# A change to a kernel

A Trainium2 kernel in raw Bass. Each change is traced through the code before it is run; then its result is given, and at the end why.

## The inputs

From the reference program:

~~~python
D_MODEL = 1024
BATCH = 1
SEQ = 256
DEPTH = 1
CHUNK = 64
N_MEM = 256
SB_HEADS = 8
SB_HEAD_DIM = 64
SB_WIDTH = SB_HEADS * SB_HEAD_DIM
SB_BLOCK = 128
CONV_CH = 256
CONV_WIDTH = 31
SSM_CH = 256
SSM_GROUP = 16
SSM_GROUPS = SSM_CH // SSM_GROUP
SSM_STATE = 64
MIX_WIDTH = SB_WIDTH + CONV_CH + SSM_CH
IN_PROJ = 3 * SB_WIDTH + 2 * CONV_CH + SSM_CH
XA_HEADS = 4
XA_HEAD_DIM = D_MODEL // XA_HEADS
XA_WIDTH = XA_HEADS * XA_HEAD_DIM
FFN_HIDDEN = ((int(math.ceil(8 * D_MODEL / 3)) + 255) // 256) * 256
EPS = 1e-6
DEPTH_2 = 2
GRID_W = 64
QBLOCK = 128
NORM_EPS = 1e-6
ROPE_THETA = 10000.0
NEG_INF = -1e30
MLA_HEADS = 8
MLA_Q_RANK = 384
MLA_KV_RANK = 256
MLA_NOPE = 64
MLA_ROPE = 32
MLA_V = 64
DIL_PAIRS = ((128, 1), (512, 4), (2048, 16))
DIL_HALF = 64
DIL_SLOTS = 4
DIL_GROUPS = len(DIL_PAIRS)
DIL_HEADS = DIL_SLOTS * DIL_GROUPS
DIL_HEAD_DIM = 64
GQA_HEADS = 16
GQA_KV_HEADS = 4
GQA_HEAD_DIM = 64
FFN_HIDDEN_2 = -(-8 * D_MODEL // (3 * 256)) * 256
def setup_inputs(seed=0):
    out = dict(first_inputs(seed))
    for name, value in second_inputs(seed + 1).items():
        if name != "x":
            out[name + "_2"] = value
    return out
def setup_inputs(seed=0):
    import zlib
    import numpy as np
    out = dict(_drawn_inputs(seed))
    spreads = {}
    factors = {'norm_mix_g': 2.799,
     'sb_q_norm_g': 8.0,
     'sb_k_norm_g': 8.0,
     'conv_ln_g': 5.487,
     'conv_ln_b': 5.408,
     'ssm_lam_re': 8.0,
     'branch_norm_g': 3.388,
     'norm_xa_g': 8.0,
     'norm_mem_g': 8.0,
     'xa_q_norm_g': 8.0,
     'xa_k_norm_g': 8.0,
     'norm_ffn_g': 4.391,
     'mix_norm_ab_2': 8.0,
     'mla_q_norm_2': 8.0,
     'mla_kv_norm_2': 8.0,
     'mix_norm_c_2': 8.0,
     'gqa_q_norm_2': 8.0,
     'gqa_k_norm_2': 8.0,
     'ffn_norm_2': 3.854,
     'final_norm_2': 2.837}
    for name, (base, spread) in spreads.items():
        noise = np.random.default_rng([zlib.crc32(name.encode()), seed]).standard_normal(out[name].shape)
        drawn = base * np.exp(spread * noise) if base else spread * noise
        out[name] = __import__('jax').numpy.asarray(drawn.astype(out[name].dtype))
    for name, factor in factors.items():
        out[name] = (out[name] * factor).astype(out[name].dtype)
    return out
~~~

## The kernel

This version passes the check below. Parts that the changes do not touch are left out, as marked.

~~~python
import math
from contextlib import ExitStack
import concourse.bass as bass
from concourse import mybir
F32 = mybir.dt.float32
F32R = mybir.dt.float32r
ALU = mybir.AluOpType
ACT = mybir.ActivationFunctionType
AX = mybir.AxisListType
P = 128
T = 256
TT = T // P
D = 1024
KC = D // P
# ... lines 15 to 18 left out
SLOTS = 3
# ... lines 20 to 28 left out
ROW = {}
_r = 0
for _n, _k in VECTORS:
    ROW[_n] = _r
    _r += _k
ROWS = _r
# ... lines 35 to 39 left out
class Plan:
# ... lines 41 to 45 left out
        self.bank = {}
        self.evac = {}
# ... lines 48 to 59 left out
        self.bank[name, idx] = len(self.ring) % 4 if bank is None else bank
        self.count[engine] += 1
        self.evac[name, idx] = (engine, self.count[engine])
# ... lines 63 to 70 left out
    def ffn(self, f):
# ... lines 72 to 74 left out
        for i in range(CHUNKS):
            for k in ("x0", "x1", "o"):
                self.piece((f"ffn{f}", k, i))
            at = self.tiles + (0 if i == 0 else 4 * i - 1)
# ... lines 79 to 167 left out
def make_stats():
# ... lines 169 to 176 left out
    no, group, at = {}, {}, 0
# ... lines 178 to 187 left out
def constant_table():
# ... lines 189 to 224 left out
    at, where = 0, {}
# ... lines 226 to 229 left out
def build(nc, ins, out, consts, const_at, early_consts):
    plan = make_plan()
    stat_no, group_no = make_stats()
    pieces = plan.pieces
    ctx = ExitStack()
    with ctx:
# ... lines 236 to 239 left out
        bank = [ctx.enter_context(nc.psum_tensor(f"bank{i}", [P, 512], F32)) for i in range(8)]
# ... lines 241 to 252 left out
        col = sb("col", [P, ROWS])
        log_dt = sb("log_dt", [P, 16])
        tap = sb("tap", [P, 62])
        qscale = sb("qscale", [P, 4])
        sq = sb("sq", [P, 2, 512])
        rms = sb("rms", [P, 2, 512])
        hf = sb("hf", [P, 2, 512])
        arena_words = 18944
        arena = sb("arena", [P, arena_words])
        used = [0]
        def room(*shape, at=None):
            if at is not None:
                used[0] = at
            words = math.prod(shape)
            start = used[0]
            used[0] += words
            assert used[0] <= arena_words, used[0]
            v = arena[:, start:start + words]
            if len(shape) == 1:
                return v
            names = "abcd"[:len(shape)]
            return v.rearrange(f"p ({' '.join(names)}) -> p {' '.join(names)}",
                               **{n: s for n, s in zip(names, shape)})
        def const(name, tensor=None, shift=0):
            at, width = const_at[name]
            return (cst if tensor is None else tensor)[:, at - shift:at - shift + width]
        at = const_at["ident"][0]
        ident2, ident32 = cst[:, at:at + 2 * P], const("ident32")
        ident, blocks, negtri, seen = (const(n) for n in ("ident", "blocks", "negtri", "seen"))
        even_group = const("even_group")
        xkn = room(KC, T, at=0)
        xv = room(TT, D)
        after_kv = used[0]
        rot_late = room(2, 4, T, at=KC * T)
        x_tok = room(TT, D, at=0)
        m_tok = room(TT, D)
        rows = room(P, at=after_kv)
        tap_rows = room(P)
        b_nat = room(2, 8, 32, at=after_kv + 8 * T)
        b_raw = room(2, 8, 16)
        c_nat = room(2, 2, 2, 64)
        c_raw = room(2, 2, 64)
        qkn = room(4, 2, T, at=after_kv)
        v_sb = room(TT, 512)
        zt = room(2, 384)
        gate = room(2, T)
        conv_y = room(2, T)
        conv_in = room(2, T + 30)
        u = room(2, T)
        rot_early = room(2, 4, T)
        bT = room(2, 2, P)
        cT = room(2, 8, 32)
        bu = room(2, 2, T)
        prod = [room(2, T) for _ in range(4)]
        conv_diag = room(2, TAPS, 32, at=used[0] - 6 * T)
        used[0] -= 2 * TAPS * 32 - 6 * T
        o_sb = room(4, T)
        pw2 = room(2, T)
        glu = room(2, 512)
        ssm_col = room(24, 8)
        ssm_y = gate
        conv_s, conv_e = rot_early[:, 0, 0:2, :], rot_early[:, 0, 2:4, :]
        ssm_e, ssm_o = rot_early[:, 1, 0:2, :], rot_early[:, 1, 2:4, :]
        conv_o = prod[0]
        rot_tmp = xkn[:, 4:8, :]
        turn = bu.rearrange("p a b t -> p (a b t)")[:, 0:512].rearrange("p (f w s n) -> p f w s n", f=2, w=2, s=8)
# ... lines 319 to 322 left out
        xqn = room(KC, T, at=after_kv)
        probs = room(2, TT, T)
        probsT = room(2, TT, T)
        after_probs = used[0]
        late = room(3378 - early_consts, at=after_probs)
# ... lines 328 to 359 left out
        tok_sums, tok_scale = sb("tok_sums", [P, 2, TT]), sb("tok_scale", [P, 2, TT])
# ... lines 361 to 363 left out
        s_x = [sem(f"x_landed{t}") for t in range(TT)]; s_mem = sem("mem_landed"); s_cst = sem("consts_landed")
        s_ident = sem("identity_landed"); s_mix = sem("mix_gain_landed")
        s_toksq = sem("token_squares_summed"); s_tokln = sem("token_mean_log"); s_tokr = sem("token_scale_ready")
        s_tok = [sem(f"tokens_scaled{t}") for t in range(TT)]
# ... lines 368 to 372 left out
        tile_done = sem("tile_done")
        ev = {"act": sem("tile_evacuated_act"), "dve": sem("tile_evacuated_dve")}
        act_step = sem("act_step"); dve_step = sem("dve_step"); pool_step = sem("pool_step")
        s_tr = sem("transposed"); s_trev = sem("transposes_evacuated")
# ... lines 377 to 387 left out
        s_bc_nat = sem("ssm_matrices_laid"); s_bcT = sem("ssm_matrices_transposed"); s_bc_ev = sem("ssm_matrices_ready")
        s_bu = sem("bu_done"); s_bu_ev = sem("bu_evacuated"); s_bu_free = sem("bu_used")
        s_state = sem("states_ready"); s_yq = sem("ssm_y_done"); s_y = sem("ssm_y_ready")
        s_z = sem("sb_scores"); s_ln = sem("sb_log1p"); s_l = sem("sb_softplus"); s_incl = sem("sb_sums")
# ... lines 392 to 406 left out
        def ring_bank(name, idx):
            return bank[plan.bank[name, idx]]
        def tile_value(name, idx):
            return plan.tile_no[name, idx] + 1
        def evac_wait(eng, name, idx):
            who, n = plan.evac[name, idx]
            eng.wait_ge(ev[who], n)
# ... lines 414 to 416 left out
        at = [0] * SLOTS
# ... lines 418 to 463 left out
        TR_RAW, TR_X, TR_ROWS, TR_MEM = 1, 5, 13, 14
# ... lines 465 to 596 left out
        def _(pool):
            pool.memset(ones[:], 1.0).then_inc(pool_step, 1)
            pool.memset(negones[:], -1.0).then_inc(pool_step, 1)
            pool.memset(eps[:], EPS).then_inc(pool_step, 1)
            pool.memset(conv_in, 0.0).then_inc(pool_step, 1)
            pool.memset(b_nat, 0.0).then_inc(pool_step, 1)
            pool.wait_ge(s_x[1], 16)
            pool.dma_start(m_tok, ins["mem"][0].rearrange("(t p) d -> p t d", p=P)).then_inc(s_mem, 16)
            for k, n in enumerate(("ssm_b_re", "ssm_b_im")):
                pool.dma_start(b_raw[:, k, :, :], ins[n][0].rearrange("(s g) q h -> (g q) s h", g=2)).then_inc(s_bc, 16)
            for k, n in enumerate(("ssm_c_re", "ssm_c_im")):
                pool.dma_start(c_raw[:, k, :, :], ins[n][0].rearrange("(a g) h q -> (g h) a q", a=2)).then_inc(s_bc, 16)
            pool.dma_start(pw2, ins["conv_pw2_w"][0].rearrange("(c p) n -> p c n", p=P)).then_inc(s_wsmall, 16)
            pool.dma_start(glu, ins["ssm_glu_w"][0].rearrange("(c p) n -> p c n", p=P)).then_inc(s_wsmall, 16)
            def add_squares(n):
                at_ = 4 * (n - 2)
                half = (x_sum[:, 0:T], x_sum[:, T:2 * T])
                pool.wait_ge(s_xsq, at_ + 2)
                if n > 2:
# ... lines 616 to 630 left out
        def _(act):
            steps = [0]
            def step(instruction):
                steps[0] += 1
                instruction.then_inc(act_step, 1)
                act.wait_ge(act_step, steps[0])
# ... lines 637 to 644 left out
            def after(name, idx):
                for g, h in plan.ends[name, idx]:
                    if g < len(pieces):
                        split(g, h)
# ... lines 649 to 651 left out
            def evacuate(name, idx, dst, scale=1.0, rows=P, cols=T, first=0, follow=True):
                b = tile_in(name, idx)
                act.activation(dst, b[first:rows, 0:cols], ACT.Copy, scale=scale).then_inc(ev["act"], 1)
                if follow:
                    after(name, idx)
            def squares(stat, number, src, width):
# ... lines 658 to 660 left out
                act.activation(sq[:, n % 2, 0:width], src, ACT.Square).then_inc(s_sq, 1)
            def x_high(n, m):
                g_ = NORM_GAIN[n] + m
                act.wait_ge(s_res, XT[n] + m + 1)
                act.activation(mem_hi[:, m, :], xT[:, m, :], ACT.Copy, scale=col[:, g_:g_ + 1]).then_inc(s_xhi, 1)
            def x_rms_of(n):
# ... lines 667 to 672 left out
                act.activation(r, ss, ACT.Ln, scale=1.0 / D, bias=eps[:, 0:1]).then_inc(s_rms, 1)
                act.wait_ge(s_rms, 2 * k + 1)
                act.activation(x_rms[:], r, ACT.Exp, scale=-0.5).then_inc(s_rms, 1)
            def x_rms_columns(n):
                k = 1 if n == 4 else 2
                act.wait_ge(s_col, k)
                act.activation(x_rms_col[:], bank[3 + 2 * k][:, 0:4].rearrange("p (t k) -> p t k", t=2), ACT.Copy).then_inc(s_colx, 1)
                act.wait_ge(s_colx, k)
            def rms_from(stat, width=T):
# ... lines 682 to 684 left out
                act.activation(r, r, ACT.Ln).then_inc(s_rms, 1)
                act.wait_ge(s_rms, 2 * n + 1)
                act.activation(r, r, ACT.Exp, scale=-0.5).then_inc(s_rms, 1)
            def rms_of(stat, src, count, width=T):
                n = stat_no[stat]
# ... lines 690 to 694 left out
                r = rms[:, n % 2, 0:width]
                act.activation(r, src, ACT.Ln, scale=1.0 / count, bias=eps[:, 0:1]).then_inc(s_rms, 1)
                act.wait_ge(s_rms, 2 * n + 1)
                act.activation(r, r, ACT.Exp, scale=-0.5).then_inc(s_rms, 1)
            def token_scale(which, tok, landed):
                for t in range(TT):
                    act.wait_ge(*landed[t])
                    act.activation((rms, o_sb)[t].rearrange("p a n -> p (a n)"), tok[:, t, :], ACT.Square,
                                   accum_out=tok_sums[:, which, t:t + 1]).then_inc(s_toksq, 1)
                act.wait_ge(s_toksq, 2 * which + 2)
                act.activation(tok_scale[:, which, :], tok_sums[:, which, :], ACT.Ln, scale=1.0 / D, bias=eps[:, 0:1])\
                   .then_inc(s_tokln, 1)
                act.wait_ge(s_tokln, which + 1)
                act.activation(tok_scale[:, which, :], tok_scale[:, which, :], ACT.Exp, scale=-0.5).then_inc(s_tokr, 1)
                act.wait_ge(s_tokr, which + 1)
            def normed_high(which, c):
                hi, gain = (act_hi, mem_hi)[which], (mix_gain, col[:, ROW["norm_mem_g"]:ROW["norm_mem_g"] + KC])[which]
                act.wait_ge(s_tr, (TR_X, TR_MEM)[which] + c + 1)
                act.activation(hi[:, c, :], bank[4 + c % 4][:, (c // 4) * T:(c // 4) * T + T], ACT.Copy,
                               scale=gain[:, c:c + 1]).then_inc(s_nhi, 1)
            act.dma_start(rows[0:KC, :], ins["norm_mix_g"].rearrange("a n -> (a n)").rearrange("(r p) -> r p", p=P)).then_inc(s_mix, 16)
            act.dma_start(cst[:, 0:P], consts[:, 0:P]).then_inc(s_ident, 16)
            act.dma_start(cst[:, P:], consts[:, P:early_consts]).then_inc(s_cst, 16)
            act.dma_start(tap_rows[0:62, :], ins["conv_dw_w"][0].rearrange("j (c p) -> (j c) p", p=P)).then_inc(s_rows, 16)
            act.dma_start(log_dt[:], ins["ssm_log_dt"][0:1, :].to_broadcast([P, 16])).then_inc(s_rows, 16)
            act.preload_act_table_set(LN_EXP_TABLES)
            act.wait_ge(pool_step, 5)
            act.wait_ge(s_tr, 1)
            act.activation(mix_gain[:], bank[4][:, 0:KC], ACT.Copy).then_inc(s_trev, 1)
            token_scale(0, x_tok, [(s_x[t], 16) for t in range(TT)])
            act.activation(sq.rearrange("p a n -> p (a n)"), x_tok[:, 1, :], ACT.Copy, scale=tok_scale[:, 0, 1:2])\
               .then_inc(s_tok[1], 1)
            act.wait_ge(s_trev, 1)
            for h in range(2):
                split(0, h)
                for c in range(4 * h, 4 * h + 4):
                    normed_high(0, c)
# ... lines 732 to 734 left out
            def sigmoid(x, dst):
                step(act.activation(dst, x, ACT.Exp, scale=-1.0))
                step(act.activation(dst, dst, ACT.Ln, bias=1.0))
                return act.activation(dst, dst, ACT.Exp, scale=-1.0)
# ... lines 739 to 744 stand in the diff
            for g in range(2):
                rws = slice(64 * g, 64 * g + 64)
# ... lines 747 to 761 stand in the diff
            act.wait_ge(s_coef, 2)
            act.activation(sin_, angle, ACT.Sin).then_inc(s_angle, 1)
            act.activation(half_sin, angle, ACT.Sin, scale=0.5).then_inc(s_angle, 1)
# ... lines 765 to 777 stand in the diff
                    act.wait_ge(s_rotr, 2)
                if s >= 2:
                    act.wait_ge(s_bu_free, s // 2)
                act.activation(bu[:, s % 2, :, :], bank[bu_bank(s)][:].rearrange("p (r t) -> p r t", r=2), ACT.Copy)\
                   .then_inc(s_bu_ev, 1)
            def qk_squares(j):
                for k, n in enumerate("qk"):
                    b = tile_in(n, j)
                    m = SQ["qk", j]
# ... lines 787 to 795 left out
            def conv_part_out():
                act.wait_ge(s_cv, 2)
                act.activation(conv_part, conv_banks[1][:], ACT.Copy).then_inc(s_cvp, 1)
            def conv_out():
                act.wait_ge(s_cvs, 1)
                for c in range(2):
                    b_ = ROW["conv_dw_b"] + c
                    last = act.activation(conv_y[:, c, :], conv_banks[0][:, c * T:c * T + T], ACT.Identity, bias=col[:, b_:b_ + 1])
                last.then_inc(s_cvy, 1)
            qk_squares(0)
# ... lines 806 to 819 stand in the diff
                if h >= 2:
                    act.wait_ge(s_sbo, h - 1)
                step(act.activation(zt[:, h % 2, :], z, ACT.Abs))
                step(act.activation(zt[:, h % 2, :], zt[:, h % 2, :], ACT.Exp, scale=-1.0))
                act.activation(zt[:, h % 2, :], zt[:, h % 2, :], ACT.Ln, bias=1.0).then_inc(s_ln, 1)
# ... lines 825 to 839 left out
            def side_work(h, slot):
# ... lines 841 to 845 left out
                if (h, slot) == (5, SLOT_B):
                    act.wait_ge(s_conv, CONV_NORMED)
                    sigmoid(conv_y, conv_e).then_inc(s_conv_act, 1)
# ... lines 849 to 861 left out
            for h in range(8):
# ... lines 863 to 867 left out
                act.activation(zt[:, h % 2, :], bank[5 + h % 2][:, 0:384], ACT.Exp).then_inc(s_w, 1)
                kv_tile(2 * h + 1)
                side_work(h, SLOT_B)
                if h % 2:
                    act.wait_ge(s_sbo, h + 1)
                    act.activation(o_sb[:, h // 2, :], bank[7][:, 0:T], ACT.Copy).then_inc(s_sbev, 1)
# ... lines 874 to 888 left out
            def x_squares(n, j):
# ... lines 890 to 894 left out
                act.activation(hf[:, j % 2, :], src, ACT.Square).then_inc(s_xsq, 1)
# ... lines 896 to 921 left out
            def attend(first, count, probs_, probsT_, out_units, started=None, ahead=None):
                for i in range(count + 3):
# ... lines 924 to 927 left out
                    if i < count:
# ... lines 929 to 932 left out
                        for t in range(TT):
                            e = act.activation(probs_[:, a % 2, t, :], score_bank(a)[:, t * T:t * T + T], ACT.Exp,
                                               bias=nmax[:, a, t:t + 1], accum_out=rsum[:, a, t:t + 1])
# ... lines 936 to 948 left out
            def unit_out(act, unit, a):
# ... lines 950 to 952 left out
                act.activation(act_hi[:, tiles[0]:tiles[1], :].rearrange("p c t -> p (c t)"),
                               bank[5 + no % 2][:, 0:width], ACT.Copy).then_inc(s_ohi, 1)
# ... lines 955 to 958 left out
            def feed_forward(f):
                base, tile0 = plan.ffn_piece[f], plan.ffn_tile[f]
                def half(g, h, i, value):
                    slot = g % SLOTS
                    act.wait_ge(s_landed[slot], dma_count[g] + i * (dma_count[g + 3] - dma_count[g]))
                    act.activation(whi[slot][:, h * 1024:h * 1024 + 1024], raw[slot][:, h * 1024:h * 1024 + 1024],
                                   ACT.Copy).then_inc(s_split_hi, 1)
# ... lines 966 to 969 left out
                def hidden_hi(i, j):
                    act.wait_ge(s_ff, 2 * CHUNKS * f + 2 * i + j + 1)
                    act.activation(hid_hi[:, j, :], f_hid[:, j, :], ACT.Copy).then_inc(s_ffhi, 1)
                def chunk(i, first=False, last=False):
                    t = tile0 + 4 * i - 1 if not first else tile0
                    back = 0 if first else 1
                    for j in range(2):
                        e, n = e_hid[:, j, :], 3 * (2 * CHUNKS * f + 2 * i + j)
                        act.wait_ge(s_gate, 2 * CHUNKS * f + 2 * i + j + 1)
                        act.activation(e, gate_hid[:, j, :], ACT.Exp, scale=-1.0).then_inc(s_gate_e, 1)
                        act.wait_ge(s_gate_e, n + 1)
                        act.activation(e, e, ACT.Ln, bias=1.0).then_inc(s_gate_e, 1)
                        act.wait_ge(s_gate_e, n + 2)
                        act.activation(e, e, ACT.Exp, scale=-1.0).then_inc(s_gate_e, 1)
# ... lines 984 to 1015 left out
            def lat_out(i):
                b = tile_in("lat", i)
                act.activation(lat[:, i, :], b[:, 0:T], ACT.Copy).then_inc(ev["act"], 1)
# ... lines 1019 to 1021 left out
            act.wait_ge(ev["act"], plan.evac["lat", 2][1])
# ... lines 1023 to 1027 left out
            act.wait_ge(ev["act"], plan.evac["lat", 4][1])
# ... lines 1029 to 1050 left out
            def mv_out():
                for i in range(2):
                    b = tile_in("mv", i)
                    act.activation(mv[:, i, :], b[:, 0:512], ACT.Copy).then_inc(ev["act"], 1)
# ... lines 1055 to 1060 left out
            def dil_out(k):
                act.wait_ge(s_do, 2 * k + 2)
                act.activation(act_hi[:, 4 + k, :], bank[5 + k][:, 0:T], ACT.Copy).then_inc(s_ohi, 1)
            attend(4, 8, probs, probsT, MLA_UNITS, mv_out, lambda: dil_exp(0))
            for s in range(4):
                for g in range(3):
# ... lines 1067 to 1069 left out
                    act.activation(dprobsT[:, g, :, :], bank[3 + (3 * s + g) % 2][:].rearrange("p (m t) -> p m t", m=TT),
                                   ACT.Copy).then_inc(s_dpte, 1)
# ... lines 1072 to 1091 left out
            def attend_pairs(first, pairs):
                for i in range(pairs + 3):
# ... lines 1094 to 1098 left out
                    for half in range(2):
                        a = first + 2 * i + half
                        if i < pairs:
# ... lines 1102 to 1104 left out
                            for t in range(TT):
                                e = act.activation(gprobs[:, a % 4, t, :], score_bank(a)[:, t * T:t * T + T], ACT.Exp,
                                                   bias=nmax[:, a, t:t + 1], accum_out=rsum[:, a, t:t + 1])
# ... lines 1108 to 1117 left out
                    if i >= 3:
                        c = i - 3
                        act.wait_ge(s_o, first + 2 * c + 2)
                        act.activation(act_hi[:, c, :], bank[6 + c % 2][:, 0:T], ACT.Copy).then_inc(s_ohi, 1)
# ... lines 1122 to 1126 left out
            for t in range(TT):
# ... lines 1128 to 1138 left out
                act.activation(final_scale[:, t, :], final_scale[:, t, :], ACT.Exp, scale=-0.5).then_inc(s_scale, 1)
        @block.vector
        def _(dve):
            steps = [0]
            def step(instruction):
                steps[0] += 1
                instruction.then_inc(dve_step, 1)
                dve.wait_ge(dve_step, steps[0])
# ... lines 1147 to 1154 left out
            def after(name, idx):
                for g, h in plan.ends[name, idx]:
                    if g < len(pieces):
                        split(g, h)
            def scaled(dst, src, gain, stat, at_=0):
                r = rms[:, stat % 2, at_:at_ + T]
                return dve.scalar_tensor_tensor(dst, src, gain, r, ALU.mult, ALU.mult)
            def rms_wait(stat):
                dve.wait_ge(s_rms, 2 * stat_no[stat] + 2)
# ... lines 1164 to 1170 left out
            def normed_low(which, c):
                hi, lo = ((act_hi, act_lo), (mem_hi, mem_lo))[which]
                gain = (mix_gain, col[:, ROW["norm_mem_g"]:ROW["norm_mem_g"] + KC])[which]
                dve.wait_ge(s_nhi, KC * which + c + 1)
                dve.scalar_tensor_tensor(lo[:, c, :], bank[4 + c % 4][:, (c // 4) * T:(c // 4) * T + T], gain[:, c:c + 1],
                                         hi[:, c, :].bitcast(F32), ALU.mult, ALU.subtract).then_inc(s_nlo, 1)
            def raw_out(j):
                dve.wait_ge(s_tr, TR_RAW + j + 1)
# ... lines 1179 to 1181 left out
            dve.wait_ge(s_tokr, 1)
            dve.tensor_scalar(hf.rearrange("p a n -> p (a n)"), x_tok[:, 0, :], tok_scale[:, 0, 0:1], None, ALU.mult)\
               .then_inc(s_tok[0], 1)
            for h in range(2):
                split(0, h)
                for c in range(4 * h, 4 * h + 4):
                    normed_low(0, c)
            raw_out(2)
            raw_out(3)
# ... lines 1191 to 1197 stand in the diff
            (dt_, lrdt, angle, mag, sin_, half_sin, cos_, ar, ai, den, fr, fi, t0, t1, turns, wr, wi) = \
                (ssm_col[:, k, :] for k in range(17))
            lr = col[:, ROW["ssm_lam_re"]:ROW["ssm_lam_re"] + 8]
            li = col[:, ROW["ssm_lam_im"]:ROW["ssm_lam_im"] + 8]
# ... lines 1202 to 1204 left out
            def reduce(x, tmp):
                step(dve.tensor_scalar(tmp, x, 1 / (2 * math.pi), ROUND, ALU.mult, ALU.add))
                step(dve.tensor_scalar(tmp, tmp, -ROUND, None, ALU.add))
                for part in PARTS:
                    step(dve.scalar_tensor_tensor(x, tmp, -part, x, ALU.mult, ALU.add))
# ... lines 1210 to 1214 left out
            step(dve.tensor_scalar(t1, t0, 16.0, None, ALU.mult))
            reduce(t1, turns)
            steps16 = const("steps").unsqueeze(1).to_broadcast([P, 8, 16])
            for w, x in enumerate((t0, t1)):
# ... lines 1219 to 1238 stand in the diff
            step(mul(t1, li, li))
            step(dve.tensor_tensor(den, t0, t1, ALU.add))
# ... lines 1241 to 1245 left out
            step(mul(fr, fr, den))
            step(mul(fi, ai, lr))
# ... lines 1248 to 1257 stand in the diff
            fib = fi.unsqueeze(2).to_broadcast([P, 8, 16])
            for k, (x0, x1, op) in enumerate(((0, 1, ALU.subtract), (1, 0, ALU.add))):
                a, b = (prod[0][:, 0, 128 * i:128 * i + 128].rearrange("p (s h) -> p s h", s=8) for i in range(2))
                step(mul(a, b_raw[:, x0, :, :], frb))
                step(mul(b, b_raw[:, x1, :, :], fib))
                for half in range(2):
                    rws = slice(64 * half, 64 * half + 64)
                    step(dve.tensor_tensor(b_nat[rws, k, :, 16 * half:16 * half + 16], a[rws], b[rws], op))
            for k, sign in enumerate((1.0, -1.0)):
                for parity in range(2):
# ... lines 1268 to 1285 stand in the diff
                tens_c, tens_s = (x[:, 1, states, :].unsqueeze(3).to_broadcast([P, 4, 16, 16]) for x in (turn_cos, turn_sin))
                c, s_ = (rot_[:, k, :, :].rearrange("p a (i j) -> p a i j", i=16) for k in range(2))
                tmp = rot_tmp.rearrange("p a (i j) -> p a i j", i=16)
                mul(c, tens_c, ones_c)
                step(mul(tmp, tens_s, ones_s))
                step(dve.tensor_tensor(c, c, tmp, ALU.subtract))
                mul(s_, tens_s, ones_c)
# ... lines 1293 to 1310 stand in the diff
                dve.wait_ge(s_bu_ev, 2 * q + 2)
                if q % 2 == 0:
                    dve.wait_ge(s_rotr, q // 2 + 1)
                if q:
                    dve.wait_ge(s_yq, q)
                else:
                    dve.wait_ge(s_cv, 2)
                step(mul(prod[0], c, re))
                step(mul(prod[1], s, im))
# ... lines 1320 to 1325 stand in the diff
                    decay = mag[:, 2 * q + k:2 * q + k + 1].to_broadcast([P, T])
                    for pr in (prod[0], prod[2]):
                        step(dve.tensor_tensor_scan(pr[:, k, :], decay, pr[:, k, :], 0.0, ALU.mult, ALU.add))
                step(mul(prod[1], c, prod[0]))
                step(dve.scalar_tensor_tensor(prod[3], s, -1.0, prod[2], ALU.mult, ALU.mult))
                step(mul(prod[0], s, prod[0]))
                mul(prod[2], c, prod[2]).then_inc(s_state, 1)
            def y_out(a):
                dve.wait_ge(s_yq, 2 * a + 2)
                d = ROW["ssm_d"] + a
                dve.scalar_tensor_tensor(ssm_y[:, a, :], u[:, a, :], col[:, d:d + 1], bank[7][:, T:2 * T], ALU.mult, ALU.add)\
                   .then_inc(s_y, 1)
            def sb_softplus(h):
                dve.wait_ge(s_ln, h + 1)
                dve.scalar_tensor_tensor(zt[:, h % 2, :], bank[5 + h % 2][:, 0:384], 0.0, zt[:, h % 2, :],
                                         ALU.max, ALU.add).then_inc(s_l, 1)
# ... lines 1342 to 1348 left out
            def conv_norm():
                rms_wait(("ln", 0))
                for c in range(2):
                    g_ = ROW["conv_ln_g"] + c
                    last = scaled(conv_s[:, c, :], conv_y[:, c, :], col[:, g_:g_ + 1], stat_no["ln", 0])
                step(last)
                for c in range(2):
                    b_ = ROW["conv_ln_b"] + c
                    last = dve.tensor_scalar(conv_y[:, c, :], conv_s[:, c, :], col[:, b_:b_ + 1], None, ALU.add)
                last.then_inc(s_conv, 1)
                dve.wait_ge(s_conv_act, 1)
                mul(conv_s, conv_y, conv_e).then_inc(s_conv, 1)
            def ssm_product():
# ... lines 1362 to 1376 stand in the diff
                    after("xk", 2 * h + 1)
                    rms_wait(("xk", h))
                    if h == 3:
                        dve.wait_ge(s_rotr, 2)
                    for k in range(2):
                        g_ = ROW["xa_k_norm_g"] + k
                        scaled(xkn[:, 2 * h + k, :], ring_bank("xk", 2 * h + k)[:, 0:T], col[:, g_:g_ + 1],
                               stat_no["xk", h]).then_inc(ev["dve"], 1)
# ... lines 1385 to 1393 left out
            for k, src in ((0, conv_o), (1, ssm_o)):
                if k == 0:
                    dve.wait_ge(s_conv_act, 2)
                rms_wait(("branch", k + 1))
# ... lines 1398 to 1408 left out
            rms_wait(("branch", 0))
# ... lines 1410 to 1417 left out
            def x_low(n, m):
                g_ = NORM_GAIN[n] + m
                dve.wait_ge(s_xhi, XT[n] + m + 1)
                dve.scalar_tensor_tensor(mem_lo[:, m, :], xT[:, m, :], col[:, g_:g_ + 1], mem_hi[:, m, :].bitcast(F32),
                                         ALU.mult, ALU.subtract).then_inc(s_xlo, 1)
# ... lines 1423 to 1444 left out
            def xq_scaled(h):
                rms_wait(("xq", h))
                for k in range(2):
                    scaled(xqn[:, 2 * h + k, :], ring_bank("xq", 2 * h + k)[:, 0:T], qscale[:, 1 + k:2 + k],
                           stat_no["xq", h]).then_inc(ev["dve"], 1)
# ... lines 1450 to 1485 left out
            def feed_forward(f, n):
# ... lines 1487 to 1502 left out
                def chunk(i, first=False, last=False):
# ... lines 1504 to 1506 left out
                    if first:
                        dve.wait_ge(s_rms, 2 * stat_no["norm", n - 1] + 2)
# ... lines 1509 to 1549 left out
                for m in range(KC):
                    dve.wait_ge(tile_done, plan.ffn_out[f] + (m | 1) + 1)
# ... lines 1552 to 1631 left out
            for s in range(4):
                for t in range(TT):
# ... lines 1634 to 1636 left out
                    dve.tensor_scalar(d, d, rsum[:, 28 + s, t:t + 1], None, ALU.mult).then_inc(s_dp, 1)
# ... lines 1638 to 1647 left out
            def g_scaled(i):
# ... lines 1649 to 1651 left out
                gain = qscale[:, 3:4] if j < 4 else col[:, ROW["gqa_k_norm_2"]:ROW["gqa_k_norm_2"] + 1]
                rms_wait(("g", j))
                for k in range(2):
                    scaled(gqn[:, j, k, :], ring_bank(name, n0 + k)[:, 0:T], gain, stat_no["g", j], k * T)\
                        .then_inc(ev["dve"], 1)
# ... lines 1657 to 1700 left out
            for t in range(TT):
                dve.wait_ge(s_scale, t + 1)
                for half in range(2):
                    at_ = slice(512 * half, 512 * half + 512)
                    dve.scalar_tensor_tensor(y_tok[:, t, at_], bank[4 + 2 * t + half][:], final_scale[:, t, :],
                                             final_gain[:, at_], ALU.mult, ALU.mult).then_inc(s_fine, 1)
        @block.tensor
        def _(pe):
# ... lines 1709 to 1750 left out
            def x_rms_columns(n):
                pe.wait_ge(s_rms, 2 * stat_no["norm", n] + 2)
# ... lines 1753 to 1785 left out
            def norm_sum(n):
                pe.wait_ge(s_acc, 4 * (n - 2) + 4)
                pe.wait_ge(s_rms, 2 * stat_no["norm", n] - 1)
# ... lines 1789 to 1792 left out
            def token_transposes(tok, which, tiles):
                for t in range(TT):
                    pe.wait_ge(s_tok[t], which + 1)
                for c in tiles:
# ... lines 1797 to 1801 left out
                    last.then_inc(s_tr, 1)
            pe.wait_ge(s_ident, 16)
            pe.wait_ge(s_mix, 16)
            pe.transpose(bank[4][:, 0:KC], rows[0:KC, :], ident[0:KC, 0:KC]).then_inc(s_tr, 1)
            for t in range(TT):
                pe.wait_ge(s_x[t], 16)
                for c in range(KC):
                    last = pe.transpose(bank[c // 2][:, (c % 2) * T + t * P:(c % 2) * T + t * P + P],
                                        x_tok[:, t, c * P:c * P + P], ident)
                    if t == TT - 1 and c % 2:
                        last.then_inc(s_tr, 1)
            pe.wait_ge(s_trev, 1)
            x_scaled = [x.rearrange("p a n -> p (a n)") for x in (hf, sq)]
            token_transposes(x_scaled, 0, range(4))
            pe.wait_ge(pool_step, 5)
            pe.wait_ge(s_raw, 2)
            for c in range(KC):
                if c % 4 == 0:
                    pe.wait_ge(s_split_lo, split_value(0, c // 4))
                pe.wait_ge(s_nlo, c + 1)
                w = [x[:, c, :] for x in weights(("w_in", "u", 0))]
                for i in range(2):
                    last = three(ring_bank("u", i)[:, 0:T], [x[:, P * i:P * i + P] for x in w],
# ... lines 1825 to 1833 left out
            pe.transpose(bank[3][:, T:T + 62], tap_rows[0:62, :], ident[0:62, 0:62]).then_inc(s_tr, 1)
# ... lines 1835 to 1840 left out
            def ssm_matrices():
                pe.wait_ge(s_bc_nat, 1)
                for k in range(2):
                    for a in range(2):
                        pe.transpose(bank[5][:, (2 * k + a) * P:(2 * k + a) * P + P],
                                     b_nat[:, k, 4 * a:4 * a + 4, :].rearrange("p s c -> p (s c)"), ident)
                        last = pe.transpose(bank[6][:, (2 * k + a) * P:(2 * k + a) * P + P],
                                            c_nat[:, k, a, :, :].rearrange("p g q -> p (g q)"), ident)
                last.then_inc(s_bcT, 1)
            def inputs_of(s):
                a, r = s // 4, slice(32 * (s % 4), 32 * (s % 4) + 32)
                if s == 0:
                    pe.wait_ge(s_bc_ev, 2)
                    evac_wait(pe, "u", 1)
                if s == 1:
                    pe.wait_ge(s_cvp, 1)
                b = bank[bu_bank(s)]
                if s >= 3:
                    pe.wait_ge(s_bu_ev, s)
                for k in range(2):
                    last = plain(b[:, k * T:k * T + T], bT[r, k, a, :], u[r, a, :], k == 0, k == 1)
                last.then_inc(s_bu, 1)
# ... lines 1863 to 1874 left out
            def conv_taps(c):
                pe.wait_ge(s_conv_in, 1)
                pe.wait_ge(s_diag, c + 1)
                pe.wait_ge(s_bc_ev, 2)
                for j in range(TAPS):
                    s = j % 2
                    b = conv_banks[s][:, c * T:c * T + T]
                    for i in range(4):
                        r, to = slice(32 * i, 32 * i + 32), 32 * ((i + s) % 4)
                        last = plain(b[to:to + 32, :], conv_diag[r, c, j, :], conv_in[r, c, j:j + T], c == 0 and j < 2, c == 1 and j >= TAPS - 2)
                last.then_inc(s_cv, 1)
            def conv_sum():
                pe.wait_ge(s_cvp, 1)
                plain(conv_banks[0][:], ident2[:, 32:32 + P], conv_part, False, True).then_inc(s_cvs, 1)
            for j in range(4):
                project("q", j, ("w_in", "q", j // 2), P * (j % 2))
                if j == 1:
                    pe.wait_ge(s_nlo, 2 * KC)
# ... lines 1893 to 1910 stand in the diff
                evac_wait(pe, "k", j)
                if h == 0:
# ... lines 1913 to 1915 left out
                q, k = qkn[r, j, 0, :], qkn[r, j, 1, :]
# ... lines 1917 to 1926 left out
            def values_of(h):
# ... lines 1928 to 1938 left out
                plain(bank[7][r, P:T], v_sb[:, 1, 64 * h:64 * h + 64], w[:, T:T + P], False, True).then_inc(s_sbo, 1)
# ... lines 1940 to 1950 left out
            def side_work(h, slot):
                if (h, slot) == (4, SLOT_A):
                    pe.wait_ge(s_cvy, 1)
                    pe.wait_ge(s_rms, 2 * stat_no["xk", 3] + 1)
# ... lines 1955 to 1959 left out
                if (h, slot) == (5, SLOT_B):
                    pe.wait_ge(s_wsmall, 32)
                    pe.wait_ge(s_rms, 2 * stat_no["ln", 0] + 1)
# ... lines 1963 to 1978 left out
            for h in range(8):
# ... lines 1980 to 1994 left out
                if h < 3:
                    pe.wait_ge(s_rms, 2 * stat_no["xk", h] + 1)
# ... lines 1997 to 2077 left out
            def feed_forward(f, n, before):
# ... lines 2079 to 2081 left out
                def hidden(i, j, value, first=False):
                    pe.wait_ge(s_split_lo, value)
                    if first:
                        for b in (2 * j, 2 * j + 1):
                            evac_wait(pe, *next(tile for tile in reversed(plan.ring[:plan.ring.index((before, 7)) + 1])
# ... lines 2087 to 2368 left out
~~~

## The check

Each version is built for the chip and then run in the instruction-level simulator with its race detector on. The run must end, and the outputs must be finite and agree with the reference within bounds. A version can fail by a data race, a semaphore race, a deadlock, NaN or inf, wrong values, a read of memory that it has not written, or a refusal by the build. The simulator fills memory that was never written with NaN and refuses most reads of bytes that still belong to an earlier tile. The race detector takes semaphore waits and drains, with what follows from them, as order. Queue order serves between TensorE's matmuls and transposes, except in the row-tile case below; on another engine it does not order a compute instruction's write after an earlier compute instruction's read, whatever the distance. It also counts as data races, when nothing orders them, two engines on one PSUM bank and 32-partition quadrant, reads included; two matmuls from different row tiles of one tiling mode into one bank and quadrant; and two Pool instructions in which different Q7 cores both read or both write the same 16 partitions, the cores being counted from each operand's start partition. A wait on an engine's compute instruction covers its earlier compute instructions. Most reads of SBUF or PSUM bytes last written under another tensor's name are refused, padding included.

## Change 1, to the kernel above

~~~diff
--- before.py
+++ after.py
@@ -739,6 +739,10 @@
             def coef(k):
                 return ssm_col[:, k, :]
             dt_, lrdt, angle, mag, sin_, half_sin = (coef(k) for k in range(6))
+            token_scale(1, m_tok, [(s_mem, 16)] * TT)
+            act.activation(m_tok[:, 1, :], m_tok[:, 1, :], ACT.Copy, scale=tok_scale[:, 1, 1:2]).then_inc(s_tok[1], 1)
+            for i in range(2):
+                evacuate("u", i, u[:, i, :])
             act.wait_ge(s_tr, TR_ROWS + 1)
             act.activation(col[:], bank[3][:, 0:ROWS], ACT.Copy).then_inc(s_trev, 1)
             act.activation(tap[:], bank[3][:, T:T + 62], ACT.Copy).then_inc(s_trev, 1)
@@ -747,15 +751,18 @@
                 last = act.activation(dt_[rws], log_dt[rws, :].rearrange("p (s g) -> p s g", g=2)[:, :, g], ACT.Exp)
             last.then_inc(s_angle, 1)
             for i in range(2):
-                evacuate("u", i, u[:, i, :])
-            token_scale(1, m_tok, [(s_mem, 16)] * TT)
-            act.activation(m_tok[:, 1, :], m_tok[:, 1, :], ACT.Copy, scale=tok_scale[:, 1, 1:2]).then_inc(s_tok[1], 1)
-            for i in range(2):
                 b = tile_in("cb", i)
                 act.activation(gate[:, i, :], b[:, 0:T], ACT.Exp, scale=-1.0).then_inc(ev["act"], 1)
-                after("cb", i)
             act.wait_ge(s_trev, 3)
             for c in range(4):
+                normed_high(1, c)
+            after("cb", 1)
+            evacuate("ca", 0, conv_y[:, 0, :])
+            act.wait_ge(ev["act"], plan.evac["cb", 1][1])
+            step(act.activation(gate, gate, ACT.Ln, bias=1.0))
+            act.activation(gate, gate, ACT.Exp, scale=-1.0)
+            evacuate("ca", 1, conv_y[:, 1, :])
+            for c in range(4, KC):
                 normed_high(1, c)
             act.wait_ge(s_coef, 1)
             act.activation(mag, lrdt, ACT.Exp).then_inc(s_angle, 1)
@@ -765,13 +772,6 @@
             act.activation(turn_sin, phase, ACT.Sin).then_inc(s_angle, 1)
             act.activation(turn_cos, phase, ACT.Sin, scale=0.5).then_inc(s_angle, 1)
             act.preload_act_table_set(LN_EXP_TABLES)
-            evacuate("ca", 0, conv_y[:, 0, :])
-            act.wait_ge(ev["act"], plan.evac["cb", 1][1])
-            step(act.activation(gate, gate, ACT.Ln, bias=1.0))
-            act.activation(gate, gate, ACT.Exp, scale=-1.0)
-            evacuate("ca", 1, conv_y[:, 1, :])
-            for c in range(4, KC):
-                normed_high(1, c)
             def bu_out(s):
                 act.wait_ge(s_bu, s + 1)
                 if s == 0:
@@ -806,14 +806,14 @@
             qk_squares(1)
             qk_squares(2)
             qk_squares(3)
-            bu_out(0)
             for i in range(4):
                 evacuate("v", i, v_sb[:, i % 2, T * (i // 2):T * (i // 2) + T])
                 if i == 0:
                     rms_of(("qk", 3), bank[4][:], 64, 512)
-                    conv_part_out()
-                    bu_out(1)
-                    conv_out()
+            conv_part_out()
+            bu_out(0)
+            bu_out(1)
+            conv_out()
             def sb_log1p(h):
                 z = bank[5 + h % 2][:, 0:384]
                 act.wait_ge(s_z, h + 1)
@@ -1191,7 +1191,13 @@
             for g in range(1, SLOTS):
                 split(g, 0)
                 split(g, 1)
+            dve.wait_ge(s_tokr, 2)
+            dve.tensor_scalar(m_tok[:, 0, :], m_tok[:, 0, :], tok_scale[:, 1, 0:1], None, ALU.mult).then_inc(s_tok[0], 1)
+            after("u", 1)
             dve.wait_ge(s_trev, 3)
+            for c in range(4):
+                normed_low(1, c)
+            after("cb", 1)
             for at_, name, factor, width in ((0, "sb_q_norm_g", 0.125, 1), (1, "xa_q_norm_g", 1 / 16, 2),
                                              (3, "gqa_q_norm_2", 0.125, 1)):
                 step(dve.tensor_scalar(qscale[:, at_:at_ + width], col[:, ROW[name]:ROW[name] + width], factor, None, ALU.mult))
@@ -1219,20 +1225,23 @@
                 step(mul(phase[:, w], x.unsqueeze(2).to_broadcast([P, 8, 16]), steps16))
             reduce(phase, phase_tmp)
             dve.tensor_scalar(phase, phase, BOUND, -BOUND, ALU.min, ALU.max).then_inc(s_coef, 1)
-            for i in range(2):
-                after("u", i)
-            dve.wait_ge(s_tokr, 2)
-            dve.tensor_scalar(m_tok[:, 0, :], m_tok[:, 0, :], tok_scale[:, 1, 0:1], None, ALU.mult).then_inc(s_tok[0], 1)
-            for i in range(2):
-                after("cb", i)
-            for c in range(4):
+            for c in range(4, KC):
                 normed_low(1, c)
+            after("ca", 1)
+            def qk_norm(j):
+                rms_wait(("qk", j))
+                for k, n in enumerate("qk"):
+                    gain = qscale[:, 0:1] if k == 0 else col[:, ROW["sb_k_norm_g"]:ROW["sb_k_norm_g"] + 1]
+                    scaled(qkn[:, j, k, :], ring_bank(n, j)[:, 0:T], gain, stat_no["qk", j], k * T)\
+                        .then_inc(ev["dve"], 1)
             dve.wait_ge(s_angle, 6)
             step(mul(turn_cos, turn_cos, turn_cos))
             dve.tensor_scalar(turn_cos, turn_cos, -2.0, 1.0, ALU.mult, ALU.add)
             step(mul(t0, half_sin, half_sin))
             dve.tensor_scalar(cos_, t0, -2.0, 1.0, ALU.mult, ALU.add).then_inc(s_coef, 1)
             dve.wait_ge(s_coef, 3)
+            qk_norm(0)
+            after("q", 1)
             step(mul(ar, mag, cos_))
             step(mul(ai, mag, sin_))
             step(mul(t0, lr, lr))
@@ -1248,10 +1257,8 @@
             step(mul(t1, t0, li))
             step(dve.tensor_tensor(fi, fi, t1, ALU.subtract))
             step(mul(fi, fi, den))
-            for i in range(2):
-                after("ca", i)
-            for c in range(4, KC):
-                normed_low(1, c)
+            qk_norm(1)
+            after("k", 1)
             dve.wait_ge(s_bc, 64)
             dve.wait_ge(pool_step, 5)
             frb = fr.unsqueeze(2).to_broadcast([P, 8, 16])
@@ -1268,18 +1275,13 @@
                     last = dve.tensor_scalar(c_nat[:, k, :, parity, :], c_raw[:, k, :, :],
                                              even_group[:, parity:parity + 1], sign, ALU.mult, ALU.mult)
             last.then_inc(s_bc_nat, 1)
+            qk_norm(2)
             dve.wait_ge(ev["act"], plan.evac["ca", 1][1])
             mul(conv_in[:, :, 30:30 + T], conv_y, gate).then_inc(s_conv_in, 1)
             for c in range(2):
                 w = tap[:].rearrange("p (j c) -> p c j", c=2)[:, c, :]
                 mul(conv_diag[:, c, :, :], w.unsqueeze(2).to_broadcast([P, TAPS, 32]),
                     ident32.unsqueeze(1).to_broadcast([P, TAPS, 32])).then_inc(s_diag, 1)
-            def qk_norm(j):
-                rms_wait(("qk", j))
-                for k, n in enumerate("qk"):
-                    gain = qscale[:, 0:1] if k == 0 else col[:, ROW["sb_k_norm_g"]:ROW["sb_k_norm_g"] + 1]
-                    scaled(qkn[:, j, k, :], ring_bank(n, j)[:, 0:T], gain, stat_no["qk", j], k * T)\
-                        .then_inc(ev["dve"], 1)
             def rotation_half(half, rot_):
                 states = slice(4 * half, 4 * half + 4)
                 ones_c, ones_s = (x[:, 0, states, :].unsqueeze(2).to_broadcast([P, 4, 16, 16]) for x in (turn_cos, turn_sin))
@@ -1293,18 +1295,17 @@
                 step(mul(tmp, tens_c, ones_s))
                 dve.tensor_tensor(s_, s_, tmp, ALU.add).then_inc(s_rotr, 1)
                 dve.wait_ge(s_rotr, half + 1)
-            for j in range(4):
-                after("q", j)
-                after("k", j)
-                qk_norm(j)
-                if j == 2:
-                    rotation_half(1, rot_late)
-                if j == 1:
-                    dve.wait_ge(s_bcT, 1)
-                    dve.tensor_copy(bT, bank[5][:].rearrange("p (k a n) -> p k a n", k=2, a=2)).then_inc(s_bc_ev, 1)
-                    dve.tensor_copy(cT, bank[6][:].rearrange("p (k s c) -> p k s c", k=2, s=8)).then_inc(s_bc_ev, 1)
-                    rotation_half(0, rot_early)
-            def state_quarter(q):
+            after("q", 3)
+            qk_norm(3)
+            after("k", 3)
+            dve.wait_ge(s_bcT, 1)
+            dve.tensor_copy(bT, bank[5][:].rearrange("p (k a n) -> p k a n", k=2, a=2)).then_inc(s_bc_ev, 1)
+            dve.tensor_copy(cT, bank[6][:].rearrange("p (k s c) -> p k s c", k=2, s=8)).then_inc(s_bc_ev, 1)
+            after("v", 1)
+            rotation_half(0, rot_early)
+            after("v", 3)
+            rotation_half(1, rot_late)
+            def state_quarter(q, between=None):
                 rot_ = rot_early if q < 2 else rot_late
                 c, s = (rot_[:, k, 2 * (q % 2):2 * (q % 2) + 2, :] for k in range(2))
                 re, im = bu[:, :, 0, :], bu[:, :, 1, :]
@@ -1320,6 +1321,8 @@
                 step(dve.tensor_tensor(prod[0], prod[0], prod[1], ALU.add))
                 step(mul(prod[2], c, im))
                 mul(prod[3], s, re).then_inc(s_bu_free, 1)
+                if between is not None:
+                    between()
                 dve.wait_ge(s_bu_free, q + 1)
                 step(dve.tensor_tensor(prod[2], prod[2], prod[3], ALU.subtract))
                 for k in range(2):
@@ -1362,15 +1365,11 @@
                 dve.wait_ge(s_glu, 2)
                 mul(ssm_o, ssm_e, bank[4][:].rearrange("p (c t) -> p c t", c=2)).then_inc(s_ssm, 1)
                 dve.wait_ge(s_ssm, 1)
-            after("v", 0)
-            after("v", 1)
-            state_quarter(0)
-            after("v", 2)
-            after("v", 3)
+            state_quarter(0, lambda: sb_softplus(0))
+            sb_softplus(1)
             UNITS = {4: conv_centre, 5: conv_norm, 7: ssm_product}
-            sb_softplus(0)
             for h in range(8):
-                if h < 7:
+                if 0 < h < 7:
                     sb_softplus(h + 1)
                 if h < 4:
                     after("xk", 2 * h)
@@ -1893,18 +1892,17 @@
                 if j:
                     sum_squares(("qk", j - 1), 0, bank[4][:], 2, True, True, blocks)
                 project("k", j, ("w_in", "k", j // 2), P * (j % 2))
-                if j == 1:
-                    ssm_matrices()
-                if j >= 2:
-                    conv_taps(j - 2)
-                if j == 3:
-                    inputs_of(0)
             for i in range(4):
                 project_tokens("v", i, ("w_in", "v", i // 2), i % 2)
                 if i == 0:
                     sum_squares(("qk", 3), 0, bank[4][:], 2, True, True, blocks)
-                    inputs_of(1)
-                    conv_sum()
+                if i == 1:
+                    ssm_matrices()
+            conv_taps(0)
+            conv_taps(1)
+            inputs_of(0)
+            inputs_of(1)
+            conv_sum()
             def scores_of(h):
                 r, j = slice(64 * (h % 2), 64 * (h % 2) + 64), h // 2
                 b = bank[5 + h % 2]
~~~

### Trace

1. Hunks, in order.
- ACT, first hunk: the memory `token_scale(1, ...)`, the m_tok scaling and the `u` evacuations move before the `col`/`tap` copies. These touch rms, o_sb, tok_sums, s_tok, u.
- ACT, second: `after("cb", 1)` only once; `normed_high` 0..3, the `ca` evacuations with the two gate steps, and `normed_high` 4..7 precede the coefficient work.
- ACT, third: the old copies of those lines go.
- ACT, fourth: `bu_out(0)` moves behind all four `v` evacuations, and `conv_part_out`, `bu_out(1)`, `conv_out` follow them.
- DVE, first to fifth: the m_tok scaling, splits and `normed_low` move earlier; `qk_norm(0..2)` are interleaved with the coefficients, `b_nat`/`c_nat` and conv_in.
- DVE, sixth: the q/k loop is unrolled; the bT/cT copies come after `after("k", 3)`; both rotation halves follow.
- DVE, seventh and eighth: `state_quarter` takes `between`; `sb_softplus(0)` runs inside quarter 0, `sb_softplus(1)` after it.
- PE: `ssm_matrices()` moves from `j == 1` of the q/k loop to after tile v 1; the conv taps, `inputs_of` and `conv_sum` come after v 3.

2. Memory scaling on ACT. `token_scale(1, ...)` writes rms and o_sb squares. It waits `s_mem` 16, then s_toksq 4, s_tokln 2, s_tokr 2. DVE scales m_tok[:,0] after `dve.wait_ge(s_tokr, 2)`, which covers the earlier ACT reads. PE's `token_transposes` waits both s_tok at `which + 1` = 2. The placement of the m_tok transposes in the PE stream is left out, so their bank timing is not claimed.

3. Gate and conv_y. ACT writes gate with Exp, counted in ev["act"]. It waits `plan.evac["cb", 1][1]` before the Ln, which is a `step`, then runs the Exp, then `evacuate("ca", 1, ...)`. DVE reads conv_y and gate after waiting ev["act"] for ca 1. A wait on an engine's compute instruction covers its earlier compute instructions, so the uncounted Exp is covered.

4. Softplus counts. Old: softplus 0 before the loop, 1 at h = 0. New: 0 in quarter 0, 1 after it, then `if 0 < h < 7` gives 2 at h = 1 through 7 at h = 6. That makes eight softplus calls in the same order. Could quarter 0 wait on something behind softplus 0? Its printed waits are s_bu_ev 2, s_rotr 1, s_cv 2 and s_bu_free 1. ACT gives s_bu_ev 2 before its first sb_log1p, so no cycle shows here.

5. Tail of the ACT/PE chain. PE: conv_taps needs s_conv_in 1, s_diag, s_bc_ev 2. Then come inputs_of(0), inputs_of(1) waiting `s_cvp` 1, and conv_sum. ACT: conv_part_out on s_cv 2 raises s_cvp, then bu_out(0), bu_out(1), then conv_out on s_cvs. DVE raises s_bc_ev after s_bcT, which PE raises after v 1. v 0 and v 1 need ring banks four tiles back, among the q/k tiles that qk_norm released earlier. No circle appears in the printed lines.

6. What now lives longer is b_nat and c_nat, since ssm_matrices moved behind two v tiles. Which arena words do they share? `xkn = room(KC, T, at=0)` takes 2048 words and `xv = room(TT, D)` another 2048, so after_kv = 4096. `b_nat = room(2, 8, 32, at=after_kv + 8 * T)` starts at 6144 and has 512 words: 6144..6656. b_raw is 6656..6912, c_nat 6912..7424, c_raw 7424..7680. `qkn = room(4, 2, T, at=after_kv)` is 4096..6144, so `v_sb = room(TT, 512)` is 6144..7168. v_sb therefore lies on all of b_nat, all of b_raw and the first half of c_nat.

7. The writers of v_sb: `evacuate("v", i, v_sb[:, i % 2, T * (i // 2):...])`.
- i = 0: v_sb[:, 0, 0:256] = 6144..6400, the k = 0 half of b_nat (8*32 = 256 words).
- i = 1: 6656..6912, b_raw.
- i = 2: 6400..6656, the k = 1 half of b_nat.
- i = 3: 6912..7168, the k = 0 half of c_nat.
Before the change PE ran `ssm_matrices()` at j = 1, well ahead of tile v 0 in PE order. An evacuation on a v tile's completion was then behind the transposes.

8. New PE order by hand: v 0; at i = 0 also the squares of qk 3; v 1; then `ssm_matrices()`, which transposes `b_nat[:, k, 4 * a:4 * a + 4, :]` and c_nat. ACT evacuates v 0 upon tile v 0, through `tile_in`, before rms_of(qk 3). Is there something that makes ACT wait for s_bcT or a later PE instruction? The printed ACT lines between `qk_squares(3)` and the v 0 copy contain no such wait. Ahead of its activation `evacuate` has only tile_in. The left-out body of tile_in could at most wait for its own tile, and waiting for more would be an unseen line. The v 0 write of 6144..6400 has no order with the PE transpose reading 6144..6400.

9. Could the opposite order be enforced, with the v 0 evacuation finished before the transposes? ssm_matrices waits only `s_bc_nat` 1, raised by DVE after b_nat and c_nat are laid, before qk_norm(2). v 1 uses the same weight piece as v 0 (`("w_in", "v", i // 2)`) and a different ring bank, released by DVE's qk_norm. Neither waits for the v 0 evacuation. So the pair is unordered, and in likely time the evacuation lands first and the transpose takes v values as the B matrix. v 1's write on b_raw is different: ssm_matrices does not read it, and the v tiles reuse banks of q/k tiles whose evacuation by qk_norm(2) follows the b_raw reads.

10. The same place again: v 2 writes 6400..6656 and v 3 writes 6912..7168. PE issues both tiles after the transposes, and matmuls complete in program order (the Trainium skill, TensorE: Matmul & The Clock Gate), so a wait on those tiles covers the reads. Only v 0 is exposed. All views belong to the one tensor `arena`, so no foreign-name refusal comes first.

11. Remaining places. rot_late (2048..4096) lies on m_tok; rotation_half(1) comes after all normed_low on DVE, whose s_nhi waits follow the PE transposes. The `prod` against `conv_diag` overlap is held by quarter 0's `dve.wait_ge(s_cv, 2)`.

12. Weighing: one certain fault, ACT's v 0 copy into v_sb against PE's transpose of b_nat, with nothing ordering them. Wrong SSM values would follow from it, but the race detector meets the pair first. Left-out lines carry a small residual of doubt. The forecast is a data race.

Verdict before the run: it fails with a data race (chance of passing: 4 in 100).

### Result

The version failed with a data race.

~~~text
RaceCondition: Single-core race (core 0)
READ(arena) without proper synchronization with prior op WRITE(arena) which is Activation instruction #84, but this READ is only synchronized with Activation instructions through #81.
Prior Instruction I-678 : ACT Activation wait:S[tile_done]>=15 out=[dt.float32@arena_set+6144:[[18944, 128], [1, 256]]] in=[dt.float32@bank2_set:[[512, 128], [1, 256]], 0, 1, 0] func=ActivationFunctionType.Copy  update:S[tile_evacuated_act]++1
Current Instruction I-4495 :  PE Matmult wait:S[ssm_matrices_laid]>=1 out=[dt.float32@bank5_set:[[512, 128], [1, 128]]] in=[dt.float32@cst_set:[[690, 128], [1, 128]], dt.float32@arena_set+6144:[[18944, 128], [1, 128]]] start_tensor_calc=True stop_tensor_calc=True is_transpose=True tile_size=(128, 128) tile_position=(0, 0) 
~~~

## Trying a fix

Steps 6 to 9 found it: instruction #84, ACT's copy into arena word 6144 on `tile_done` 15, is the v 0 evacuation, and I-4495 is the PE transpose of `b_nat`, which knows ACT only through #81. The transposes must be issued before tile v 0, whose count the copy already waits for.

~~~diff
--- before.py
+++ after.py
@@ -1893,10 +1893,9 @@
                     sum_squares(("qk", j - 1), 0, bank[4][:], 2, True, True, blocks)
                 project("k", j, ("w_in", "k", j // 2), P * (j % 2))
+            ssm_matrices()
             for i in range(4):
                 project_tokens("v", i, ("w_in", "v", i // 2), i % 2)
                 if i == 0:
                     sum_squares(("qk", 3), 0, bank[4][:], 2, True, True, blocks)
-                if i == 1:
-                    ssm_matrices()
             conv_taps(0)
             conv_taps(1)
~~~

Every `v` evacuation now follows a tile issued behind the transposes, so its tile wait covers their reads. No count changes. The new wait point needs `s_bc_nat` 1, which DVE raises before `qk_norm(2)`, and tile v 0 likely waits for that norm anyway to get its bank, so no circle appears. The remaining risk is a second fault in the moved convolution, `bu` or weight-split lines, which the run had not reached; it is moderate. Chance of passing: 72 in 100.

The patched version passed the check.

The run confirms that the pair in the message is ordered and that the check finds no second fault; the patched version was not run on a chip. The patch cures the fault. It gives up one part of the change, the place of `ssm_matrices()` behind v 1, so PE waits for `s_bc_nat` before v 0. That v 0 waits for `qk_norm(2)` anyway is a guess at left-out lines. The "must" above is too strong: arena space for `b_nat` apart from `v_sb`, or an ACT wait for `s_bcT` ahead of the v 0 copy, would also remove this race. The ACT wait was not run.

## Why change 1 failed

The deciding rule comes from the check: between engines, only semaphore waits and drains, with what follows from them, give order. Before the change the same overlap was safe because the transposes stood ahead of v 0 in PE order, and the copy's wait for that tile covered them.

The Trainium skill (Trainium Architecture — The Big Picture) calls unsynchronized access to the same memory by independent engines a real hazard, so a chip could transpose v values as the B matrix (not run).

The trace in hindsight. The forecast was right. Step 1 miscounts the DVE hunks: there are seven. The q/k loop is unrolled in the fifth, `between` comes in the fifth and sixth, and the softplus calls move in the seventh. Step 6 decided it with the address sum, and steps 7 to 9 followed it to the missing order.

Step 8 rested on the unprinted body of `tile_in`. The message settles that doubt: the copy waits only for `tile_done` >= 15. The bank release in step 9 rested on the left-out `project_tokens`; the ring arithmetic fits, since v 0 is the 15th tile and 14 % 4 gives bank2. The message says nothing of the copies of v 1 to v 3; the patched version passed with them in place.

To carry over. When a change moves a reader later in one engine's stream, compute which other views share its arena words, and check that each writer meant to come after the reader is still ordered behind its completion, directly or through what other waits imply. A wait for a tile issued ahead of the reader does not give that order.
